# A change to a kernel

A Trainium2 kernel in raw Bass. Each change is traced through the code before it is run; then its result is given, and at the end why.

## The inputs

From the reference program:

~~~python
D_MODEL = 1024
BATCH = 1
SEQ = 512
DEPTH = 1
CHUNK = 64
EPS = 1e-6
N_BRANCH = 2
CONV_DIM = D_MODEL
CONV_WIDTH = 3
SSM_EXPAND = 2
D_SSM = SSM_EXPAND * D_MODEL
SSM_HEAD_DIM = 64
SSM_HEADS = D_SSM // SSM_HEAD_DIM
SSM_GROUPS = 8
SSM_STATE = 128
SSM_CONV_WIDTH = 4
SSM_CONV_DIM = D_SSM + 2 * SSM_GROUPS * SSM_STATE
DT_MIN = 1e-3
DT_MAX = 1e-1
D_FF = 4 * D_MODEL
N_MOD = 6
N_HEADS_A = 8
HEAD_DIM_A = 64
N_IDX_HEADS = 16
IDX_DIM = 64
TOPK_MAX = 256
N_HEADS_B = 8
QK_NOPE_DIM = 64
QK_ROPE_DIM = 32
V_DIM_B = 64
Q_LORA = 384
KV_LORA = 256
D_MIX = N_HEADS_A * HEAD_DIM_A + N_HEADS_B * V_DIM_B
D_FF_2 = 2816
ROPE_THETA = 10000.0
Q_BLOCK = 128
PROJ_SIZES = (
    N_HEADS_A * HEAD_DIM_A,
    HEAD_DIM_A,
    HEAD_DIM_A,
    N_IDX_HEADS * IDX_DIM,
    IDX_DIM,
    N_IDX_HEADS,
    Q_LORA,
    KV_LORA,
    QK_ROPE_DIM,
)
D_PROJ = sum(PROJ_SIZES)
_drawn_inputs = setup_inputs
def setup_inputs(seed=0):
    out = dict(first_inputs(seed))
    for name, value in second_inputs(seed + 1).items():
        if name != "x":
            out[name + "_2"] = value
    return out
def setup_inputs(seed=0):
    import zlib
    import numpy as np
    out = dict(_drawn_inputs(seed))
    spreads = {}
    factors = {'ssm_conv_b': 8.0,
     'd_skip': 4.972,
     'g_q_lat_2': 5.78,
     'g_kv_lat_2': 3.131,
     'g_ffn2_2': 3.033}
    for name, (base, spread) in spreads.items():
        noise = np.random.default_rng([zlib.crc32(name.encode()), seed]).standard_normal(out[name].shape)
        drawn = base * np.exp(spread * noise) if base else spread * noise
        out[name] = __import__('jax').numpy.asarray(drawn.astype(out[name].dtype))
    for name, factor in factors.items():
        out[name] = (out[name] * factor).astype(out[name].dtype)
    return out
~~~

## The kernel

This version passes the check below. Parts that the changes do not touch are left out, as marked.

~~~python
from contextlib import ExitStack, contextmanager
import numpy as np
import concourse.bass as bass
from concourse import mybir
F32 = mybir.dt.float32
F32R = mybir.dt.float32r
ALU = mybir.AluOpType
ACT = mybir.ActivationFunctionType
AX_X = mybir.AxisListType.X
P = 128
T = 512
TB = T // P
D = 1024
KB = D // P
# ... lines 15 to 33 left out
NH, HD = 8, 64
# ... lines 35 to 41 left out
TILES_START = KB
TILES_SCAN = TILES_START + 1 + GROUPS * (6 + 8) + 8
TILES_BEFORE_UP = TILES_SCAN + 8 + 16 + 16 + 8
TILES_BEFORE_MIX2 = TILES_SCAN + 8 + 16 + 16 + 8 + 64 + 68
VECS, VROWS = 24, 77
PAD = 12
HALVES = (slice(0, T // 2), slice(T // 2, T))
OPS_BEFORE_OUT = KB + 2 * GROUPS + 2 * KB
# ... lines 50 to 56 stand in the diff
def pool_bank(n):
    return n % 4 if n < POOL_OF_FOUR else n % 2
def score_part(n):
    return n // 6, n % 2, n % 3 + 1
def item(i):
    if i < NLAT:
        h, q = divmod(i, TB)
    else:
        q, h = divmod(i - NLAT, NH)
    return h, q, (q + 1) * P
class Tally:
    def __init__(self, name):
        self.name, self.base, self.per, self.i, self.local = name, 0, 0, None, 0
    def add(self, n=1):
        self.local += n
    def now(self, more=0):
        v = self.base + self.local + more
        return v + self.per * self.i if self.i is not None and self.per else v
# ... lines 75 to 82 left out
def turns(eng, n, tallies, per):
    for name in per:
        tallies[name]
    with eng.Fori(0, n) as i:
        for t in tallies.all.values():
            t.base, t.local, t.i, t.per = t.base + t.local, 0, i, per.get(t.name, 0)
        yield i
    wrong = {t.name: t.local for t in tallies.all.values() if t.local != t.per}
    assert not wrong, f"a turn moves {wrong}"
    for t in tallies.all.values():
        t.base, t.local, t.i, t.per = t.base + t.per * n, 0, None, 0
def r32(ap):
    return ap.bitcast(F32)
def build(nc, a, out):
    ctx = ExitStack()
    with ctx:
# ... lines 99 to 109 left out
        ident = fixed("ident", [P, P])
# ... lines 111 to 132 left out
        X = [ctx.enter_context(nc.psum_tensor(f"X{b}", [P, T], F32)) for b in range(4)]
# ... lines 134 to 136 left out
        split_a = (("ahi", [P, KB, T], F32R), ("alo", [P, KB, T], F32R))
        def after_a(tag, *specs):
            return phase(*((n + tag, s, d) for n, s, d in split_a), *specs)[2:]
        ahi, alo, xin, *araw = phase(*split_a, ("xin", [P, TB, D]), *((f"araw{u}", [P, UNIT]) for u in range(8)),
# ... lines 141 to 166 left out
        (kF, otok, pT, qF, qaF, kaF, kiF, va, wix, score, tab64, tab32, qtok, rtmp, vt, rl, biasM, rtok, sm1, nmx,
         sums, rec, m8) = after_a(
            "_t", ("kF", [QH, NH, T]), ("otok", [P, TB, D]), ("pT", [P, 2, T]), ("qF", [QH, NH, T]),
# ... lines 170 to 174 left out
        (lat, _, lhi, llo) = after_a("_l", ("lat", [P, TB, LATB * P]), ("lat_pad", [P, 4 * P * NH - TB * LATB * P]),
# ... lines 176 to 191 left out
        tile_done = sem("tile_done")
        g_free = [sem(f"g_free{b}") for b in range(4)]
        aux_done = sem("aux_done")
        x_free = [sem(f"x_free{b}") for b in range(4)]
# ... lines 196 to 200 left out
        val_ready, val_hi = sem("val_ready"), sem("val_hi")
        act_ready = sem("act_ready")
# ... lines 203 to 218 left out
        pool_done = sem("pool_done")
        lg_done, sm_ready, p_ready = sem("lg_done"), sem("sm_ready"), sem("p_ready")
        pT_ready, pv_done, o_ready = sem("pT_ready"), sem("pv_done"), sem("o_ready")
# ... lines 222 to 234 left out
        def unit(t, k=KB, n=UC):
            return t[:, 0:k * n].rearrange("p (k n) -> p k n", k=k)
        block = ctx.enter_context(nc.Block())
        @block.sync
        def _(sp):
# ... lines 240 to 264 left out
            sp.dma_start(ident[:], a["ident"]).then_inc(c_landed, 16)
# ... lines 266 to 285 left out
            def bc_load(g):
                if t["seg"].base + t["seg"].local:
# ... lines 288 to 334 left out
            with turns(sp, 2, t, {"n": 2, "ada": 2}) as i:
                for m in range(2):
                    load(w_in[:, :, bass.ds(C_GL + D + (2 * i + m) * UC, UC)])
                sp.wait_ge(tile_done, TILES_SCAN)
# ... lines 339 to 355 left out
            for j in range(4):
                load(w_up[:, :, j * UC:(j + 1) * UC])
                if j == 1:
                    sp.wait_ge(tile_done, TILES_BEFORE_UP)
# ... lines 360 to 389 left out
            sp.wait_ge(tile_done, TILES_BEFORE_MIX2)
# ... lines 391 to 413 left out
        def _(pe):
# ... lines 415 to 428 left out
            def take_x(b):
                used = t[f"x{b}"]
                if used.i is not None or used.now() != 0:
                    pe.wait_ge(x_free[b], used.now())
                used.add()
                return X[b]
            def fm_tile(s, m, rh, rl, k=KB, n=UC, b=None, each=None):
# ... lines 436 to 438 left out
                for j in range(k):
                    if each is not None:
                        pe.wait_ge(act_ready, each.now(j + 1))
# ... lines 442 to 444 left out
                last.then_inc(tile_done, 1)
            def half_tile(s, m, half, wh, wl, rh, rl, each=None, k=KB):
                bank = G[2 * s + m] if half else take_g(2 * s + m)
                f, h = slice(m * P, (m + 1) * P), HALVES[half]
                for j in range(k):
                    if each is not None:
                        pe.wait_ge(act_ready, each.now(j + 1))
# ... lines 452 to 464 left out
            def tok_part(dst, s, b, k, n, rh, rl, width=None, each=None):
                wh, wl = unit(whi[s], k, width or n), unit(wlo[s], k, width or n)
                tk = slice(b * P, (b + 1) * P)
                for j in range(k):
                    if each is not None:
                        pe.wait_ge(act_ready, each.now(j + 1))
# ... lines 471 to 474 left out
            def tok_unit(n=UC, each=None):
                s = next_unit()
                for half in range(2):
# ... lines 478 to 481 left out
                    last.then_inc(tile_done, 1)
# ... lines 483 to 487 left out
            def operand(n):
                t["op"].add(n)
                pe.wait_ge(act_ready, t["op"].now())
            pe.wait_ge(c_landed, 32)
            pe.transpose(take_x(0)[:, 0:KB], vc[:], ident[0:KB, 0:KB]).then_inc(aux_done, 1)
# ... lines 493 to 501 left out
            for k in range(KB):
                turn_features(k, xin).then_inc(tile_done, 1)
# ... lines 504 to 516 left out
            pe.transpose(bank[:, 2 * P:2 * P + VROWS], v3[0:VROWS, :], ident[0:VROWS, 0:VROWS]).then_inc(aux_done, 1)
# ... lines 518 to 538 left out
            for j in range(KB):
                pe.wait_ge(act_ready, t["op"].now(j + 1))
# ... lines 541 to 543 left out
            last.then_inc(tile_done, 1)
            t["op"].add(KB)
            def turn_dt():
                pe.wait_ge(dt_ready, 1)
                bank = take_x(0)
                for c in range(TB):
                    last = pe.transpose(bank[:, c * HEADS:(c + 1) * HEADS], ss[0:HEADS, c * P:(c + 1) * P],
                                        ident[0:HEADS, 0:HEADS])
                last.then_inc(aux_done, 1)
            def scan_turn(gemm, ssd, outp, dt=False):
                if gemm:
                    sx = next_unit()
                    fm_tile(sx, 0, ahi, alo)
# ... lines 557 to 563 left out
                if gemm:
                    fm_tile(sx, 1, ahi, alo)
                if ssd:
                    t["xf"].add(4)
                    pe.wait_ge(xf_ready, t["xf"].now())
                    for half in range(2):
                        bank = take_x(half)
                        for c in range(2):
                            ck = slice((2 * half + c) * P, (2 * half + c + 1) * P)
                            for b in range(2):
                                last = pe.transpose(bank[:, c * GW + b * P:c * GW + (b + 1) * P], xf[:, b, ck], ident[:])
                        last.then_inc(aux_done, 1)
                    bank = take_x(2)
                    for c in range(TB):
                        last = pe.transpose(bank[:, c * P:(c + 1) * P], xf[:, 2, c * P:(c + 1) * P], ident[:])
# ... lines 579 to 584 left out
                if gemm:
                    fm_unit(ahi, alo)
# ... lines 587 to 609 left out
                if gemm:
                    sz = next_unit()
                    fm_tile(sz, 0, ahi, alo)
# ... lines 613 to 620 left out
                if gemm:
                    fm_tile(sz, 1, ahi, alo)
                if ssd:
                    t["yt"].add()
                    pe.wait_ge(ytok_ready, t["yt"].now())
                    for b in range(2):
                        bank = take_x(b)
                        for c in range(TB):
                            last = pe.transpose(bank[:, c * P:(c + 1) * P], ytok[:, c, b * P:(b + 1) * P], ident[:])
# ... lines 630 to 646 left out
            fm_tile(s, 0, ahi, alo)
# ... lines 648 to 651 left out
            fm_tile(s, 1, ahi, alo)
# ... lines 653 to 658 left out
            with turns(pe, 2, t, {**both, "ada": 2}) as i:
                for m in range(2):
                    fm_unit(ahi, alo)
                    ada_columns(16 + 4 * i + 2 * m)
            for first in (24, 32):
                with turns(pe, 2, t, {**both, "ada": 2}) as i:
                    for m in range(2):
                        fm_unit(ahi, alo)
                        ada_columns(first + 4 * i + 2 * m)
            operand(KB)
            with turns(pe, 4, t, both):
                fm_unit(ahi, alo)
# ... lines 671 to 679 left out
            for u in range(2):
                for m in range(2):
                    pe.wait_ge(xa_ready, 2 * u + m + 1)
                    half_tile(pair[u], m, 1, unit(whi[pair[u]]), unit(wlo[pair[u]]), chi, clo).then_inc(tile_done, 1)
                    if u == 0 and m == 0:
                        half_sum(1, 0)
            def slab(ups, k, last=False, src=(ahi, alo), hid=(hhi, hlo)):
# ... lines 687 to 693 left out
            def turn_out(k, blocks, ready):
                pe.wait_ge(xg_ready, ready)
                for b in blocks:
                    bank = take_x(b) if k % 4 == 0 else X[b]
                    last = pe.transpose(bank[:, k % 4 * P:(k % 4 + 1) * P], xg[:, k, b * P:(b + 1) * P], ident[:])
                return last
            def last_pair(n, rh, rl):
                slots = []
                def part(k, half):
                    s, m = slots[k // 2 - 2], k % 2
                    last = half_tile(s, m, half, unit(whi[s], n), unit(wlo[s], n), rh, rl, k=n)
                    last.then_inc(tile_done if half else half_done, 1)
# ... lines 706 to 741 left out
            for half in range(2):
                for u in range(2):
# ... lines 744 to 746 left out
                    for m in range(2):
                        last = half_tile(pair[u], m, half, unit(weights[0]), unit(weights[1]), ahi, alo,
                                         t["op"] if u + m == 0 else None)
                        if half:
                            last.then_inc(tile_done, 1)
                        elif u == 0 and m == 0:
                            half_sum(0, 1)
                t["op"].add(KB)
            fm_unit(ahi, alo)
            ada_columns(40, facc)
            fm_unit(ahi, alo)
# ... lines 758 to 781 left out
            swiglu((ahi, alo), (hhi, hlo), twice=True)
            def pool():
                b = pool_bank(t["pool"].local)
                t["pool"].add()
                return take_x(b)
            def tok_parts(n=UC, after=None, each=None):
                s = next_unit()
                for half in range(2):
                    bank = take_g(half)
                    for c in range(2):
                        b = 2 * half + c
                        last = tok_part(bank[:, c * UC:c * UC + n], s, b, KB, n, ahi, alo, UC, each if b == 0 else None)
                        if c:
                            last.then_inc(tile_done, 1)
                        if after is not None:
                            after(b)
            def latent_parts(first, k, n, after):
                s = next_unit()
                for b in range(TB):
                    bank = take_g(b % 2)
                    tok_part(bank[:, 0:n], s, b, k, n, lhi[:, first:first + k, :], llo[:, first:first + k, :])\
                        .then_inc(tile_done, 1)
                    after(b)
            def turn_latent(first, n):
                pe.wait_ge(lat_done, 1)
                for j in range(first, first + n):
                    bank = pool()
                    for b in range(TB):
                        last = pe.transpose(bank[:, b * P:(b + 1) * P], lat[:, b, j * P:(j + 1) * P], ident[:])
                    last.then_inc(pool_done, 1)
            def turn_keys():
                t["k"].add(2)
                pe.wait_ge(k_ready, t["k"].now())
                for keys in (kk, qtok[:, :, UC:UC + P]):
                    bank = pool()
                    for b in range(TB):
                        last = pe.transpose(bank[:, b * P:(b + 1) * P], keys[:, b, :], ident[:])
                    last.then_inc(pool_done, 1)
                t["fm"].add(2)
            def turn_heads(n, w):
                t["k"].add()
                pe.wait_ge(k_ready, t["k"].now())
                for j in range(n):
                    bank = pool()
                    for b in range(TB):
                        last = pe.transpose(bank[0:w, b * P:(b + 1) * P], qtok[:, b, j * w:(j + 1) * w], ident[:])
                    last.then_inc(pool_done, 1)
                t["fm"].add(n)
            def index_scores(u, part):
                pe.wait_ge(fm_ready, 4 + 2 * u)
                for n in range(4 * part - 4, 4 * part):
# ... lines 833 to 835 left out
                    pe.matmul(pool()[:, 0:w], qaF[rows, 2 * (u % 2) + j, q * P:(q + 1) * P], kiF[rows, 0:w],
                              start=True, stop=True).then_inc(pool_done, 1)
            def logits(i):
# ... lines 839 to 844 left out
                if i < NLAT:
# ... lines 846 to 852 left out
            def turn_p(i):
# ... lines 854 to 856 left out
                for j in range(q + 1):
                    last = pe.transpose(bank[:, j * P:(j + 1) * P], pw[i % 4][:, j * P:(j + 1) * P], ident[:])
                last.then_inc(pool_done, 1)
            def values(i):
# ... lines 861 to 864 left out
                for j in range(q + 1):
                    v = vt[:, j, h * HD:(h + 1) * HD] if i < NLAT else va[:, j, :]
# ... lines 867 to 903 left out
            assert t["pool"].local == POOL_OF_FOUR
            def steps(n):
                for _ in range(n):
                    attend(t["at"].now())
                    t["at"].add()
            def after_qa(b):
                if b == 0:
                    turn_heads(4 if t["at"].now() == 0 else 2, QH if t["at"].now() == 0 else P)
                steps(4)
            tok_parts(after=after_qa)
# ... lines 914 to 920 stand in the diff
                last.then_inc(pool_done, 1)
            def out_tile(k0, m):
                if m % 4 == 0:
                    t["os"].base = next_unit()
# ... lines 925 to 937 stand in the diff
                    out_tile(4, m)
                if i in A_TURN:
                    turn_block(A_TURN[i])
            turn_block(3)
            operand(4)
            for m in range(KB):
                out_tile(0, m)
            swiglu((hhi, hlo), (ahi, alo), last=True)
        @block.scalar
        def _(act):
            t = Tallies()
            slot = [0]
            def split_next(loads=1, aside=None):
# ... lines 951 to 954 left out
                if aside is not None:
                    act.activation(aside[:], raw[s][:], ACT.Copy).then_inc(hi_split, 1)
                    return
                if s or t["tile"].i is not None or t["tile"].now():
                    act.wait_ge(tile_done, t["tile"].now())
                act.activation(whi[s][:], raw[s][:], ACT.Copy).then_inc(hi_split, 1)
            def tile():
                t["tile"].add()
                act.wait_ge(tile_done, t["tile"].now())
# ... lines 964 to 982 left out
            def high(dst, src, bias=None):
                t["val"].add()
                act.wait_ge(val_ready, t["val"].now())
                if bias is None:
                    act.activation(dst, src, ACT.Copy).then_inc(val_hi, 1)
                else:
                    act.activation(dst, src, ACT.Identity, bias=bias).then_inc(val_hi, 1)
# ... lines 990 to 1001 left out
            act.sem_inc(x_free[0], 1)
# ... lines 1003 to 1007 left out
            def copy_x(k):
                tile()
                t["x"].add()
                act.activation(xT[:, k, :], G[k % 4][:], ACT.Copy).then_inc(x_ready, 1)
# ... lines 1012 to 1021 left out
            for k in range(KB):
                act.wait_ge(xn_done, k + 1)
                act.activation(xn[k], G[k % 4][:], ACT.Copy).then_inc(g_free[k % 4], 1)
# ... lines 1025 to 1028 left out
            act.activation(whi[0][:, 0:KB * HEADS], raw[0][:, 0:KB * HEADS], ACT.Copy).then_inc(hi_split, 1)
            split_next()
            act.wait_ge(coef_ready, 1)
            for k in range(KB):
                act.activation(ahi[:, k, :], xn[k], ACT.Identity, scale=coef[:, k:k + 1], bias=modT[:, 0, k:k + 1])\
                    .then_inc(val_hi, 1)
            t["val"].add(KB)
            tile()
            act.activation(ss[0:HEADS, :], G[0][0:HEADS, :], ACT.Copy).then_inc(dt_ready, 1)
            act.wait_ge(dt_ready, 1)
            act.sem_inc(g_free[0], 1)
            def unit(loads=1):
                s = slot[0] ^ 1
                split_next(loads)
                return s
# ... lines 1044 to 1051 left out
            def conv_in(b, m, blk):
# ... lines 1053 to 1056 left out
                act.activation(pre[:, m, 3:3 + T], G[b][:], ACT.Copy).then_inc(pre_ready, 1)
                act.wait_ge(pre_ready, t["pre"].now())
                act.sem_inc(g_free[b], 1)
            def scan_parts(g, conv=None):
                t["aux"].add(2)
                aux()
                act.activation(btok[:], X[2][:].rearrange("p (c n) -> p c n", c=TB), ACT.Copy)\
                    .then_inc(x_free[2], 1)
# ... lines 1065 to 1125 left out
            act.activation(acT[0:HEADS, :], X[2][0:HEADS, :], ACT.Copy).then_inc(acT_ready, 1)
# ... lines 1127 to 1144 left out
            gated(cv[:, 0, :], s, 0, ACT.Copy)
            root(X[2], 2, GW)
            gated(cv[:, 1, :], s, 1, ACT.Copy)
# ... lines 1148 to 1156 left out
            for m in range(2):
                gated(cv[:, m, :], s, m, ACT.Copy, used=True)
# ... lines 1159 to 1174 left out
            with turns(act, 2, t, {**both, "tile": 4, "sg": 2}):
                s = unit()
                for m in range(2):
                    gated(ccs[:, m, :], s, m, ACT.Copy, used=True)
# ... lines 1179 to 1208 left out
            def half_highs(half, first, n):
                for k in range(first, first + n):
                    high(ahi[:, k, HALVES[half]], sq[:, k % 2, HALVES[half]], modT[:, 3, k:k + 1])
# ... lines 1212 to 1239 left out
            def stream(hi, gain, k, twice=False):
                t["x"].add()
                act.wait_ge(x_ready, t["x"].now())
                act.activation(hi[:, k, :], xT[:, k, :], ACT.Identity, scale=gain[:, k:k + 1]).then_inc(val_hi, 1)
# ... lines 1244 to 1250 left out
            def ffn_turn(first=False, last=False):
# ... lines 1252 to 1256 left out
                for u in range(4):
                    unit()
                    t["tile"].add(2)
                    for k in (2 * u, 2 * u + 1):
                        if last:
                            stream(ahi, gf, k, True)
# ... lines 1263 to 1271 left out
            def swiglu(hid, loads_after=1, last=False, twice=False):
# ... lines 1273 to 1281 left out
                def slab(pairs, loads_after=1, last=False, first=False):
# ... lines 1283 to 1297 left out
                    for u in range(2 if last else 4):
                        unit(loads_after if u == 3 else 1)
                        t["tile"].add(2)
                        for k in (2 * u, 2 * u + 1):
                            if last:
                                final(k)
                            elif pairs == 3:
                                stream(ahi, gmixT, k)
# ... lines 1306 to 1337 left out
                def half_out(first):
                    for b in range(first, first + 2):
                        act.activation(xout[:, b, 0:T], X[b][:], ACT.Copy).then_inc(x_free[b], 1)
# ... lines 1341 to 1345 left out
            def fm(dst, w=P):
                b = pooled()
                t["fm"].add()
                act.activation(dst, X[b][0:w, :], ACT.Copy).then_inc(fm_ready, 1)
                act.wait_ge(fm_ready, t["fm"].now())
                act.sem_inc(x_free[b], 1)
            def pooled():
                b = pool_bank(t["pool"].local)
                t["pool"].add()
                act.wait_ge(pool_done, t["pool"].now())
                return b
            def index_relus(part):
                for n in range(4 * part - 4, 4 * part):
                    w = (score_part(n)[2] + 1) * P
                    b = pooled()
                    if t["rl"].local >= 2:
# ... lines 1362 to 1365 left out
                    act.sem_inc(x_free[b], 1)
            def attend(i):
# ... lines 1368 to 1372 left out
                if 2 <= i < NALL + 2:
                    w = item(i - 2)[2]
                    b = pooled()
                    if i >= 4:
                        act.wait_ge(pv_done, i - 3)
                    act.activation(pT[:, i % 2, 0:w], X[b][:, 0:w], ACT.Copy).then_inc(pT_ready, 1)
                    act.wait_ge(pT_ready, i - 1)
                    act.sem_inc(x_free[b], 1)
            def latent_highs(first, n):
                for j in range(first, first + n):
                    b = pooled()
                    act.activation(lhi[:, j, :], X[b][:], ACT.Identity, scale=v3T[:, latg0 + j:latg0 + j + 1])\
                        .then_inc(val_hi, 1)
            unit()
            for u in range(3):
# ... lines 1388 to 1394 left out
                for half in range(2):
                    tile()
                    link(act.activation(lat[:, 2 * half:2 * half + 2, u * UC:u * UC + w],
                                        G[half][:].rearrange("p (b n) -> p b n", b=2)[:, :, 0:w], ACT.Copy))
# ... lines 1399 to 1431 left out
                for i in range(16 * u, 16 * u + 16):
                    attend(i)
                t["tile"].add(2)
            for j in range(2):
                fm(qaF[:, 2 + j, :])
            def block_highs(q):
                b = pooled()
                act.activation(ahi[:, 0:4, q * P:(q + 1) * P], X[b][:].rearrange("p (k n) -> p k n", k=4), ACT.Copy)\
# ... lines 1440 to 1452 stand in the diff
                    block_highs(A_TURN[i])
            block_highs(3)
            for u in range(2):
                unit()
                t["tile"].add(4)
                for k in range(4 * u, 4 * u + 4):
                    stream(hhi, gf2T, k)
            swiglu(ahi, last=True)
# ... lines 1461 to 1476 left out
        def _(dve):
# ... lines 1478 to 1480 left out
            def unit(last=False, aside=None):
                s = slot[0]
                if aside is not None:
                    slot[0] ^= 1
                    t["hi"].add()
                    dve.wait_ge(hi_split, t["hi"].now())
                    tt(aside[1][:], raw[s][:], r32(aside[0][:]), ALU.subtract).then_inc(lo_split, 1)
                elif not last:
                    slot[0] ^= 1
                    t["hi"].add()
                    dve.wait_ge(hi_split, t["hi"].now())
                    tt(wlo[s][:], raw[s][:], r32(whi[s][:]), ALU.subtract).then_inc(lo_split, 1)
                return s ^ 1
            def tile():
                t["tile"].add()
                dve.wait_ge(tile_done, t["tile"].now())
# ... lines 1497 to 1503 left out
            def signal(ins, s, name, free=None):
                t[name].add()
                ins.then_inc(s, 1)
                if free is not None:
                    dve.wait_ge(s, t[name].now())
                    dve.sem_inc(free, 1)
            def low(dst, hi, src, bias=None):
                t["vhi"].add()
                t["op"].add()
                dve.wait_ge(val_hi, t["vhi"].now())
                if bias is None:
                    tt(dst, src, r32(hi), ALU.subtract).then_inc(act_ready, 1)
                else:
                    stt(dst, src, bias, r32(hi), ALU.add, ALU.subtract).then_inc(act_ready, 1)
# ... lines 1518 to 1527 left out
            def invert(b):
                t["rt"].add()
                dve.wait_ge(rt_ready, t["rt"].now())
                dve.sem_inc(x_free[b], 1)
                link(dve.reciprocal(rinv[:], rinv[:]))
                t["aux"].add()
            def norm_split(hi, lo, gain, bias=None):
                add_squares()
                invert(1)
                dve.wait_ge(tile_done, t["tile"].now())
                def value(k):
                    dve.wait_ge(act_ready, t["op"].now())
                    signal(stt(sq[:, k % 2, :], xT[:, k, :], gain[:, k:k + 1], rinv[:], ALU.mult, ALU.mult),
# ... lines 1541 to 1560 left out
            def ada_unit(buf, acc):
                b = t["ada"].local % 2
# ... lines 1563 to 1570 left out
            for k in range(KB):
# ... lines 1572 to 1574 left out
                elif k < KB - 1:
# ... lines 1576 to 1586 left out
            tt(wlo[0][:, 0:n0], raw[0][:, 0:n0], r32(whi[0][:, 0:n0]), ALU.subtract).then_inc(lo_split, 1)
# ... lines 1588 to 1593 left out
            dve.sem_inc(x_free[1], 1)
# ... lines 1595 to 1598 left out
            dve.sem_inc(x_free[3], 1)
# ... lines 1600 to 1602 left out
            def value(k):
                if k >= 2:
                    dve.wait_ge(act_ready, t["op"].now())
                signal(ts(sq[:, k % 2, :], xn[k], coef[:, k:k + 1], modT[:, 0, k:k + 1], ALU.mult, ALU.add),
                       val_ready, "val")
            value(0)
            for k in range(KB):
# ... lines 1610 to 1612 left out
                low(alo[:, k, :], ahi[:, k, :], sq[:, k % 2, :])
# ... lines 1614 to 1623 left out
            dve.sem_inc(x_free[0], 1)
# ... lines 1625 to 1638 left out
            def convs(first, blks):
                steps = []
                for m, blk in zip((first, first + 1), blks):
                    t["pre"].add()
                    seen = t["pre"].local
                    def step(j, m=m, blk=blk, seen=seen):
                        if j == 0:
                            dve.wait_ge(pre_ready, t["pre"].now(seen - t["pre"].local))
# ... lines 1647 to 1661 left out
            def decay_parts(q):
                for half in range(2):
                    aux()
                    tt(by_head(xdt[:, 2 * half:2 * half + 2, :]), two(X[half]),
                       group_heads(DT, 2 * half, 2 * half + 2, q), ALU.mult).then_inc(x_free[half], 1)
# ... lines 1667 to 1670 left out
                dve.sem_inc(x_free[3], 1)
# ... lines 1672 to 1681 left out
            def state_parts(q, between):
# ... lines 1683 to 1685 left out
                for c in (1, 2):
# ... lines 1687 to 1692 left out
                    if c == 1:
                        link(ins)
                        dve.sem_inc(x_free[2], 1)
                    else:
                        signal(ins, st_ready, "st", x_free[3])
# ... lines 1698 to 1700 left out
                dve.sem_inc(x_free[2], 1)
                link(tt(by_head(ytok[:, 3:4, :]), X[3][:, 0:GW].rearrange("p (c r d) -> p c r d", c=1, r=RH),
                        group_heads(EAC, 3, 4, q), ALU.mult))
                dve.sem_inc(x_free[3], 1)
                dve.tensor_copy(ytok[:, 0, :], X[0][:, 0:GW])
                tt(ytok[:, 1, :], ytok[:, 1, :], X[0][:, GW:2 * GW], ALU.add).then_inc(x_free[0], 1)
                signal(tt(ytok[:, 2:4, :], ytok[:, 2:4, :], X[1][:].rearrange("p (c n) -> p c n", c=2), ALU.add),
                       ytok_ready, "yt", x_free[1])
                for b in range(2):
# ... lines 1710 to 1712 left out
                    dve.sem_inc(x_free[b], 1)
                    tt(yf[:, b, :], yf[:, b, :], zs[:, b, :], ALU.mult).then_inc(yf_ready, 1)
            def scan_turn(g, gemm, ssd, outp, s=None):
                q = g - 1
                steps = []
                if outp:
                    t["sq"].add(2)
                    dve.wait_ge(sq_ready, t["sq"].now())
                    signal(tt(ss[:], sq[:, 0, :], sq[:, 1, :], ALU.add), ss_added, "ss")
# ... lines 1722 to 1727 left out
                if outp:
                    invert(2)
                    for b in range(2):
                        signal(stt(sq[:, b, :], yf[:, b, :], v3T[:, bass.ds(normw0 + 2 * (g - 2) + b, 1)], rinv[:],
# ... lines 1732 to 1752 left out
                elif ssd:
# ... lines 1754 to 1759 left out
                elif gemm:
# ... lines 1761 to 1767 left out
            tt(heads(TOEND), X[1][:, 0:P].rearrange("p (c h) -> p c h", c=TB), heads(AC), ALU.subtract)\
# ... lines 1769 to 1771 left out
            for b in range(3):
                dve.sem_inc(x_free[b], 1)
            scan_turn(1, True, True, False)
            with turns(dve, GROUPS - 2, t, {"hi": 4, "tile": 14, "aux": 10, "sq": 2, "ss": 1, "rt": 1, "val": 2,
                                            "vhi": 2, "op": 2, "pre": 4, "exp": 4, "st": 1, "yt": 1, "step": 18}) as i:
# ... lines 1777 to 1782 left out
            def group_sums():
                t["sq"].add(2)
                dve.wait_ge(sq_ready, t["sq"].now())
                signal(tt(ss[:], sq[:, 0, :], sq[:, 1, :], ALU.add), ss_added, "ss")
            def group_values(g):
                invert(2)
                for b in range(2):
                    signal(stt(sq[:, b, :], yf[:, b, :], v3T[:, normw0 + 2 * g + b:normw0 + 2 * g + b + 1], rinv[:],
# ... lines 1791 to 1794 left out
            def conv_products(s):
                for m in range(2):
                    tile()
                    signal(tt(pre[:, m, 3:3 + T], G[2 * s + m][:], cv[:, m, :], ALU.mult), sg_used, "used", g_free[2 * s + m])
# ... lines 1799 to 1894 left out
            def residual(s, m, k, gain):
# ... lines 1896 to 1898 left out
                signal(stt(dst, src, gain, dst, ALU.mult, ALU.add), x_ready, "x", g_free[2 * s + m])
# ... lines 1900 to 1907 left out
            def second_half(k):
                h, s, m = HALVES[1], pair[k // 2 - 2], k % 2
                tile()
                signal(stt(xT[:, k, h], G[2 * s + m][:, h], modT[:, 2, k:k + 1], xT[:, k, h], ALU.mult, ALU.add), x_ready, "x",
# ... lines 1912 to 1919 left out
            def half_invert(b, half):
                t["rt"].add()
                dve.wait_ge(rt_ready, t["rt"].now())
                dve.sem_inc(x_free[b], 1)
                link(dve.reciprocal(rinv[:, HALVES[half]], rinv[:, HALVES[half]]))
                t["aux"].add()
            def half_value(k, half):
                h = HALVES[half]
                dve.wait_ge(act_ready, t["op"].now())
                signal(stt(sq[:, k % 2, h], xT[:, k, h], coef[:, k:k + 1], rinv[:, h], ALU.mult, ALU.mult), val_ready, "val")
            def half_low(k, half):
                h = HALVES[half]
                low(alo[:, k, h], ahi[:, k, h], sq[:, k % 2, h], modT[:, 3, k:k + 1])
# ... lines 1933 to 1970 left out
            def stream(hi, lo, gain, k, twice=False):
                t["vhi"].add()
                t["op"].add()
                dve.wait_ge(val_hi, t["vhi"].now())
                stt(lo[:, k, :], xT[:, k, :], gain[:, k:k + 1], r32(hi[:, k, :]), ALU.mult, ALU.subtract)\
                    .then_inc(act_ready, 1)
# ... lines 1977 to 1986 left out
            def ffn_turn(first=False, last=False):
                for u in range(4):
# ... lines 1989 to 1991 left out
                    for m in range(2):
                        gate_used(s, m)
                        signal(tt(sq[:, m, :], gs[:, m, :], gs[:, m, :], ALU.mult), val_ready, "val")
# ... lines 1995 to 1997 left out
                if first:
                    dve.wait_ge(ada_used, 24)
                    link(tt(modT[:, 5, :], X[3][:, 40:48], badaT[:, 40:48], ALU.add))
                    dve.sem_inc(x_free[3], 1)
                for u in range(4):
                    s = unit()
                    for m in range(2):
                        residual(s, m, slice(2 * u + m, 2 * u + m + 1), modT[:, 5, 2 * u + m:2 * u + m + 1])
                        if last:
                            stream(ahi, alo, gf, 2 * u + m, True)
            ffn_turn(True)
            with turns(dve, 2, t, {"hi": 8, "tile": 16, "sg": 8, "val": 8, "vhi": 8, "op": 8, "x": 8}):
# ... lines 2010 to 2013 left out
            def swiglu(hid, last=False, twice=False):
                s0 = unit()
                invert(1)
                if twice:
                    aux()
                    link(stt(rr[:], X[0][:], 1.0 / D, rinv[:], ALU.mult, ALU.mult))
                    dve.sem_inc(x_free[0], 1)
# ... lines 2021 to 2030 left out
                def slab(pairs, last=False, first=False):
                    for u in range(pairs):
                        s = unit() if u or not first else s0
                        for m in range(2):
                            tile()
                            signal(tt(gs[:, m, :], G[2 * s + m][:], norms[:], ALU.mult), gr_ready, "gr",
# ... lines 2037 to 2052 left out
                    for u in range(2 if last else 4):
                        s = unit()
                        for m in range(2):
                            residual(s, m, slice(2 * u + m, 2 * u + m + 1), 0.5)
                            if pairs == 3 and not last:
                                stream(ahi, alo, gmixT, 2 * u + m)
# ... lines 2059 to 2064 left out
                def last_pair():
# ... lines 2066 to 2074 left out
                    def second_half(k):
                        tile()
                        signal(part(k, odd), x_ready, "x", g_free[2 * slots[k // 2 - 2] + k % 2])
# ... lines 2078 to 2087 left out
                    dve.sem_inc(x_free[2], 1)
# ... lines 2089 to 2108 left out
            dve.sem_inc(x_free[2], 1)
# ... lines 2110 to 2132 left out
            def key_half(half):
# ... lines 2134 to 2143 left out
                signal(tt(wix[:, b2, :], src[:, :, M_WI:M_WI + IDX_HEADS], rows_of(1, 2 * half, 2, IDX_HEADS), ALU.mult),
                       k_ready, "k", g_free[half])
            def latent_lows(first, n):
                for j in range(first, first + n):
                    b = pool_bank(t["pool"].local)
                    t["pool"].add()
                    t["vhi"].add()
                    dve.wait_ge(val_hi, t["vhi"].now())
                    signal(stt(llo[:, j, :], X[b][:], v3T[:, latg0 + j:latg0 + j + 1], r32(lhi[:, j, :]), ALU.mult,
                               ALU.subtract), act_ready, "op", x_free[b])
# ... lines 2154 to 2239 left out
            def some_rounds(n):
                for _ in range(n):
                    next(rounds, None)
            def blocks_turned(n):
                t["pool"].add(n)
                t["fm"].add(n)
                dve.wait_ge(pool_done, t["pool"].now())
            for u in range(2):
                unit()
                if u:
                    some_rounds(1)
                    blocks_turned(4)
                else:
                    turned(2)
                for b in range(TB):
                    query_block(b)
# ... lines 2256 to 2266 stand in the diff
                dve.wait_ge(p_ready, 4 * g + 4)
                link(dve.reciprocal(rec[:, at:at + 4], sums[:, at:at + 4]))
                dve.wait_ge(pv_done, 4 * g + 4)
                if g < NH:
                    dst = otok[:, :, D // 2 + g * HD:D // 2 + (g + 1) * HD]
                else:
                    dst = otok[:, (g - NH) // 2, g % 2 * UC:(g % 2 + 1) * UC].rearrange("p (h d) -> p h d", h=4)
# ... lines 2274 to 2280 stand in the diff
                    _, q, w = item(i)
                    if i < NLAT:
                        scale, mask = QH ** -0.5, biasM[:, T - w:T]
                    else:
                        scale, mask = HD ** -0.5, score[:, SOFF[q]:SOFF[q] + w] if q else nmask[:]
                    dve.wait_ge(lg_done, i + 1)
                    if i >= 4:
                        dve.wait_ge(pT_ready, i - 3)
# ... lines 2289 to 2292 left out
                if i >= 8 and i % 4 == 0:
                    heads_out(i // 4 - 2)
            for u in range(2):
                unit()
                turned(2 if u else 4)
                for i in range(16 * u, 16 * u + 16):
                    attend(i)
                    if i % 8 == 5:
# ... lines 2301 to 2307 stand in the diff
                b = pool_bank(t["pool"].local)
                t["pool"].add()
                t["vhi"].add()
                dve.wait_ge(val_hi, t["vhi"].now())
                cut = slice(q * P, (q + 1) * P)
                signal(tt(alo[:, 0:4, cut], X[b][:].rearrange("p (k n) -> p k n", k=4), r32(ahi[:, 0:4, cut]),
                          ALU.subtract), act_ready, "op", x_free[b])
            def out_tile(m, final):
                tile()
                ins = stt(xT[:, m, :], G[m % 2][:], 1.0, xT[:, m, :], ALU.mult, ALU.add)
                if final:
                    signal(ins, x_ready, "x", g_free[m % 2])
                else:
                    link(ins)
                    dve.sem_inc(g_free[m % 2], 1)
            for i in range(2 * 16, STEPS):
# ... lines 2324 to 2342 stand in the diff
            block_low(3)
            for u in range(2):
                unit()
                for m in range(4 * u, 4 * u + 4):
                    out_tile(m, True)
                    stream(hhi, hlo, gf2T, m)
            swiglu((ahi, alo), last=True)
INPUTS = ("x", "c", "w_ada", "b_ada", "ln1", "ln2", "w_in", "conv_w", "ssm_conv_w", "ssm_conv_b", "dt_bias",
          "a_log", "d_skip", "ssm_norm_w", "w_conv_out", "w_ssm_out", "w_o", "w_up", "w_down", "final_norm",
          "g_ffn1_2", "w1_gate_2", "w1_up_2", "w1_down_2", "g_mix_2", "w_in_2", "g_q_lat_2", "g_kv_lat_2",
          "w_uq_2", "w_ukv_2", "w_out_2", "g_ffn2_2", "w2_gate_2", "w2_up_2", "w2_down_2", "g_final_2")
def constants():
# ... lines 2355 to 2363 left out
    return {
        "ident": np.eye(P, dtype=np.float32),
# ... lines 2366 to 2383 left out
~~~

## The check

Each version is built for the chip and then run in the instruction-level simulator with its race detector on. The run must end, and the outputs must be finite and agree with the reference within bounds. A version can fail by a data race, a semaphore race, a deadlock, NaN or inf, wrong values, a read of memory that it has not written, or a refusal by the build. The simulator fills memory that was never written with NaN and refuses most reads of bytes that still belong to an earlier tile.

## Change 1, to the kernel above

~~~diff
--- before.py
+++ after.py
@@ -50,7 +50,8 @@
 XREADY_END = 8 + 8 + 32 + 8 + 24 + 8 + 24 + 8
 NLAT, NALL = 32, 64
 STEPS = NALL + 6
-B_TURN, B_FIRST, B_EVERY = 38, 40, 3
+B_TURN, B_FIRST, B_EVERY = {32: 4, 33: 5, 34: 6, 37: 7}, 39, 3
+SPLIT_B, SPLIT_A_HIGH, SPLIT_A_LOW = 35, 50, 52
 A_TURN = {46: 0, 54: 1, 62: 2}
 POOL_OF_FOUR = LATB + 2 + 4 * (2 + 12) + 3 * 4
 SOFF = {1: 0, 2: 256, 3: 640}
@@ -914,7 +915,7 @@
             tok_parts(after=after_qa)
             turn_heads(2, P)
             def turn_block(q):
-                pe.wait_ge(o_ready, 2 + q)
+                pe.wait_ge(o_ready, NH // 2 + 1 + q)
                 bank = pool()
                 for k in range(4):
                     last = pe.transpose(bank[:, k * P:(k + 1) * P], otok[:, q, k * P:(k + 1) * P], ident[:])
@@ -925,13 +926,14 @@
                 fm_tile(t["os"].base, m % 4, ahi[:, k0:k0 + 4, :], alo[:, k0:k0 + 4, :], 4, T, m % 2)
             for i in range(t["at"].now(), STEPS):
                 attend(i)
-                if i == B_TURN:
-                    pe.wait_ge(o_ready, 1)
-                    for k in range(4, KB):
-                        bank = pool()
-                        for b in range(TB):
-                            last = pe.transpose(bank[:, b * P:(b + 1) * P], otok[:, b, k * P:(k + 1) * P], ident[:])
-                        last.then_inc(pool_done, 1)
+                if i in B_TURN:
+                    k = B_TURN[i]
+                    pe.wait_ge(o_ready, k - 3)
+                    bank = pool()
+                    for b in range(TB):
+                        last = pe.transpose(bank[:, b * P:(b + 1) * P], otok[:, b, k * P:(k + 1) * P], ident[:])
+                    last.then_inc(pool_done, 1)
+                if i == B_FIRST:
                     operand(4)
                 m, rest = divmod(i - B_FIRST, B_EVERY)
                 if 0 <= m < KB and rest == 0:
@@ -1440,13 +1442,14 @@
                     .then_inc(val_hi, 1)
             for i in range(2 * 16, STEPS):
                 attend(i)
-                if i == B_TURN:
+                if i in B_TURN:
                     act.wait_ge(tile_done, t["tile"].now())
-                    for k in range(4, KB):
-                        b = pooled()
-                        act.activation(ahi[:, k, :], X[b][:], ACT.Copy).then_inc(val_hi, 1)
-                m, rest = divmod(i - B_FIRST, B_EVERY)
-                if 0 <= m < KB and rest == 0 and m % 4 == 0:
+                    b = pooled()
+                    act.activation(ahi[:, B_TURN[i], :], X[b][:], ACT.Copy).then_inc(val_hi, 1)
+                if i == SPLIT_B:
+                    unit()
+                    t["tile"].add(4)
+                if i == SPLIT_A_HIGH:
                     unit()
                     t["tile"].add(4)
                 if i in A_TURN:
@@ -2256,11 +2259,14 @@
                     if u == 0 and b:
                         index_sums(3, b)
                 dve.sem_inc(k_ready, 1)
-                unit()
-                some_rounds(1)
+                if u:
+                    unit()
+                    some_rounds(1)
                 blocks_turned(4)
                 for b in range(TB):
                     key_block(u, b)
+                    if u == 0 and b == 1:
+                        unit()
                 dve.sem_inc(k_ready, 1)
             def heads_out(g):
                 b, at = 2 + g % 2, 4 * (g % 4)
@@ -2274,7 +2280,7 @@
                 link(tt(dst, X[b][:, 0:UC].rearrange("p (m d) -> p m d", m=4),
                         rec[:, at:at + 4].unsqueeze(2).broadcast_to([P, 4, HD]), ALU.mult))
                 dve.sem_inc(x_free[b], 1)
-                if g >= NH - 1 and g % 2:
+                if g % 2:
                     dve.sem_inc(o_ready, 1)
             def attend(i):
                 if i < NALL:
@@ -2301,7 +2307,7 @@
                         rope_half(i // 8 % 2)
                         if i % 16 > 8:
                             dve.sem_inc(k_ready, 1)
-                    elif i % 4:
+                    else:
                         some_rounds(1)
             t["pool"].add(2)
             def block_low(q):
@@ -2324,19 +2330,19 @@
                 if i == NLAT + 24:
                     some_rounds(3 * TOPK // 8 + 1)
                 attend(i)
-                some_rounds(1)
+                if i in (36, 38) or i > 38 and i != SPLIT_A_LOW:
+                    some_rounds(1)
                 m, rest = divmod(i - 1 - B_FIRST, B_EVERY)
                 if 0 <= m < KB and rest == 0:
                     out_tile(m, False)
-                if i == B_TURN:
-                    for k in range(4, KB):
-                        b = pool_bank(t["pool"].local)
-                        t["pool"].add()
-                        t["vhi"].add()
-                        dve.wait_ge(val_hi, t["vhi"].now())
-                        signal(tt(alo[:, k, :], X[b][:], r32(ahi[:, k, :]), ALU.subtract), act_ready, "op", x_free[b])
-                m, rest = divmod(i - B_FIRST, B_EVERY)
-                if 0 <= m < KB and rest == 0 and m % 4 == 0:
+                if i in B_TURN:
+                    k = B_TURN[i]
+                    b = pool_bank(t["pool"].local)
+                    t["pool"].add()
+                    t["vhi"].add()
+                    dve.wait_ge(val_hi, t["vhi"].now())
+                    signal(tt(alo[:, k, :], X[b][:], r32(ahi[:, k, :]), ALU.subtract), act_ready, "op", x_free[b])
+                if i in (SPLIT_B, SPLIT_A_LOW):
                     unit()
                 if i in A_TURN:
                     block_low(A_TURN[i])
~~~

### Trace

1. The hunks in order.
 - Constants: `B_TURN` becomes `{32: 4, 33: 5, 34: 6, 37: 7}`. `B_FIRST` goes from 40 to 39. New names are `SPLIT_B` 35, `SPLIT_A_HIGH` 50 and `SPLIT_A_LOW` 52.
 - PE `turn_block`: the `o_ready` threshold goes from `2 + q` to `NH // 2 + 1 + q`.
 - PE attend loop: one transpose block per listed step, banks X[0] and X[1], semaphores `o_ready` and `pool_done`; `operand(4)` moves to step 39.
 - ACT attend loop: one copy into `ahi[:, k, :]` per listed step, each after a `tile_done` wait. `unit()` and `t["tile"].add(4)` move from steps 40 and 52 to steps 35 and 50.
 - DVE key units: for u = 0 `unit()` moves into the `key_block` loop, and one round goes.
 - DVE `heads_out`: `o_ready` is incremented for every odd g.
 - DVE first 32 steps: `elif i % 4` becomes `else` before `some_rounds(1)`.
 - DVE last loop: the rounds are gated, one `alo[:, k, :]` block is written per listed step, and `unit()` moves to steps 35 and 52.

2. `o_ready` counts. Do the new thresholds name the right data? `heads_out(i // 4 - 2)` runs at steps 8, 12, and so on, so g = 1, 3, 5, 7 run at DVE steps 12, 20, 28, 36 and bring `o_ready` to 1, 2, 3, 4. Feature block k of `otok` holds columns k*128 to k*128+127. For g < 8 the destination is `D // 2 + g * HD`, so g = 0, 1 fill k = 4 and g = 6, 7 fill k = 7. PE waits `k - 3`: 1, 2, 3, 4. For the A blocks, g = 9 gives 5 and g = 15 gives 8; PE waits 4 + 1 + q, which is 5 to 8. Each wait follows the second writer of its block. The thresholds close.

3. Pool order. Do three engines still agree on the bank? PE does `attend(i)` and then `pool()`. ACT does `attend(i)` and then `pooled()`. DVE does `attend(i)` and then `pool_bank(t["pool"].local)` with an add. All are keyed on the same `B_TURN`. Past `POOL_OF_FOUR` the bank is n % 2, and `heads_out` reads banks 2 + g % 2, so the pool and value banks are apart. The `take_x` wait still guards each reuse. The pool count adds of `attend` are partly left out, but the inserted take sits after `attend` on every engine.

4. Does step 32 write `ahi` while PE still reads it? `after_qa(b)` calls `steps(4)` for b = 0 to 3, so two `tok_parts` calls cover steps 0 to 31. Each raises `tile_done` by 2 through `if c: last.then_inc(tile_done, 1)`. ACT adds 2 after each group of 16 steps. Let N be the ACT count on entering the loop at i = 32; it covers both calls. The wait in `if i in B_TURN: act.wait_ge(tile_done, t["tile"].now())` is for N at i = 32, 33 and 34. PE issued the tiles that reach N before the attend step 31 of its last `after_qa`, so these three waits are met. The `ahi` and `alo` overwrites for k = 4, 5, 6 are safe, the `alo` one through `val_hi`.

5. ACT step 35: `if i == SPLIT_B: unit()` then `t["tile"].add(4)`. `unit()` calls `split_next`, which waits `tile_done` for N before writing the weight slot of the last query unit. That is the right condition and it is met. The ACT count then becomes N + 4, standing for the four tiles m = 0 to 3 of the first w_out unit.

6. ACT step 37, k = 7: what does `act.wait_ge(tile_done, t["tile"].now())` now ask for? Nothing lowers the count between steps 35 and 37, so it asks for N + 4. In the old order the turn ran at step 38 and the first add at step 40, so the wait asked only for N.

7. Who raises `tile_done` from N to N + 4? In the PE attend loop the only printed producers are the `fm_tile` calls of `out_tile(4, m)`, where m comes from `divmod(i - B_FIRST, B_EVERY)`. These are m = 0 at i = 39, m = 1 at 42, m = 2 at 45 and m = 3 at 48. `attend` and the transposes at steps 32 to 37 signal `lg_done`, `pv_done` or `pool_done` where printed. Some lines of the attend helpers are left out, but the count rules out a hidden tile increment there: the old ACT loop added 4 per unit of four `out_tile` calls and no more.

8. Can PE reach step 39's tile without ACT's step 37? PE at i == B_FIRST = 39 runs `operand(4)`, which adds 4 to `t["op"]` and waits `act_ready` for that many. The four increments are the four DVE writes of `alo[:, k, :]`, k = 4, 5, 6, 7. The last is DVE's step 37: `t["vhi"].add()`, `dve.wait_ge(val_hi, t["vhi"].now())`, then the subtract that signals `act_ready`. The matching `val_hi` increment is on ACT's copy into `ahi[:, 7, :]`, which comes after the wait for N + 4 on the same queue.

9. The cycle is closed. ACT step 37 waits for four tiles of PE. PE step 39 waits for `act_ready` of k = 7. DVE step 37 waits for `val_hi` from ACT step 37. Could an older surplus satisfy any arm? For `tile_done` to reach N + 4 early, N would have to lag the real count by four. Then the old `unit()` at step 52, waiting N + 4, would not have covered m = 0 to 3, whose weight slot it overwrites. The add of 2 per query unit also keeps N exact. For `act_ready`, `operand(4)` in the old text consumed exactly these four signals. For `val_hi`, DVE counts each one in turn. No surplus exists on any arm, and no timing changes it.

10. Remaining places. The second weight split: ACT at step 50 waits N + 4, meaning m = 3 at step 48, which would be reachable; PE takes the second w_out unit at m = 4, i = 51, from the split made at step 35. DVE's low part at step 52 follows `hi_split`. DVE's moved `unit()` for u = 0 falls after `key_block(0, 1)`, whose own weights were split by the preceding unit, so PE can deliver those tiles first. The order closes.

11. Rounds. `else` adds some rounds in steps 0 to 31, while steps 32 to 35, 37 and 52 lose theirs. The generator is left out, so whether every top-k mask is complete for items of q = 1 from step 40 cannot be shown. This lies after the stop in step 9 in any case.

12. Weighing. The cycle among ACT step 37, DVE step 37 and PE step 39 is certain on every schedule and is met before the moved rounds could influence masks at step 40. The other changes traced close, apart from the unseen round count. The forecast is a hang: the early `t["tile"].add(4)` at `SPLIT_B` makes the wait before the k = 7 copy ask for tiles that themselves need that copy.

Verdict before the run: it deadlocks (chance of passing: 3 in 100).

### Result

The version deadlocked.

~~~text
DeadlockException: Deadlock detected!
simulate(): machine quiescent with 6 timeline(s) still parked — deadlock:
  Core 0: ACT waits for PE, PE waits for ACT.
  The program has branches, so an instruction said to be still to come may never run.
  Core 0: ACT is stuck at I-12023 (EventSemaphore, just before kernel.py:1448): tile_done (Sem124) is 345 and must be >= 349. PE I-7511 (Matmult, kernel.py:445) would add 1, but comes 15 instructions after I-7493, where PE is stuck; 83 more instructions would add to it.
  Core 0: PE is stuck at I-7493 (EventSemaphore, just before kernel.py:859): x_free0 (Sem130) is 71 and must be >= 72. ACT I-12038 (EventSemaphore, just before kernel.py:1373) would add 1, but comes 9 instructions after I-12023, where ACT is stuck; 17 more instructions would add to it.
  Core 0: SP is stuck at I-16629 (FusedRegOps, just before kernel.py:254): lo_split (Sem123) is 143 and must be >= 144. DVE I-15918 (TensorTensor, kernel.py:1495) would add 1, but comes 111 instructions after I-15755, where DVE is stuck; 35 more instructions would add to it.
  Core 0: PL is stuck at I-16584 (EventSemaphore, just after kernel.py:1478): barrier_Pool_Activation_PE_DVE_SP_gather (Sem96) is 0 and must be >= 4. SP I-16581 (Drain, just after kernel.py:412) would add 1, but comes 52 instructions after I-16629, where SP is stuck; 3 more instructions would add to it.
  ... the rest is left out
~~~

## Trying a fix

Trace steps 6 to 9 found this: ACT at kernel.py:1448 holds `tile_done` 345 and asks for 349, the four tiles added at `SPLIT_B`. PE, parked on `x_free0`, cannot reach them. The k = 7 copy needs only the query tiles, so its wait must drop those four.

~~~diff
--- before.py
+++ after.py
@@ -1444,5 +1444,5 @@
                 attend(i)
                 if i in B_TURN:
-                    act.wait_ge(tile_done, t["tile"].now())
+                    act.wait_ge(tile_done, t["tile"].now(-4 if i > SPLIT_B else 0))
                     b = pooled()
                     act.activation(ahi[:, B_TURN[i], :], X[b][:], ACT.Copy).then_inc(val_hi, 1)
~~~

At step 37 ACT now waits for 345, already reached, and that count covers the last reads of the old `ahi` block. The tally is untouched, so the weight split at step 50 still waits for 349. The remaining risk is a fault that the deadlock hid: the moved top-k rounds may leave a mask unfinished at step 40, and their generator is left out. The order of the printed waits otherwise closes, which makes a pass more likely than not. Chance of passing: 82 in 100.

The patched version passed the check.

The patched version passed the check, though it was not run on a chip. The patch cures the fault: the step 37 wait drops only the four tiles that the k = 7 copy does not need, and no order that the copy needs goes with it. No part of the change is given up, and the wait at step 50 keeps its count. The rounds generator is left out; the pass bears out its schedule for this check only.

## Why change 1 failed

The deciding rule comes from the code: a wait may not ask for increments that work queued behind it on its own queue must first enable. Before the change `B_TURN` was 38 and the first `t["tile"].add(4)` came at step 40, so the wait before the copies asked only for the query tiles. A chip would hang too, since the waits sit in the program. The debugging page of the Trainium skill lists an unsatisfiable set of semaphore waits as a cause of hangs.

The trace in hindsight. The forecast of a hang was right. Step 6 decided it: the wait for N + 4 is the 349 of the message, against 345.

Steps 9 and 12 name another wait of PE in the cycle than the one that the run met. The `operand(4)` wait of step 8 is in the code, but PE parked before it, on `x_free0` in the attend helpers, and the reported cycle is ACT with PE, which closes through DVE: the `x_free0` increment that PE needs is the one of DVE's step 37, behind its `val_hi` wait for ACT's k = 7 copy, and the first tile that ACT needs comes 15 instructions after the wait where PE is stuck.

The message bears out steps 7 and 9 on `tile_done`: there was no surplus of it. Step 11 rested on the left-out rounds generator; the patched version keeps the same round schedule and passes, so that doubt closes for the check. Step 10's placing of the moved DVE `unit()` also leaned on left-out lines, and the patched version keeps it.

To carry over. When a running count is advanced earlier in a loop, re-evaluate every later wait that reads it with `now()`, and check that the increments it then demands do not depend on work queued behind that wait on the same engine.
